# A change to a kernel

A Trainium2 kernel in Tile. Each change is traced through the code before it is run; then its result is given, and at the end why.

## The inputs

From the reference program:

~~~python
D_MODEL = 1024
BATCH = 1
SEQ = 256
DEPTH = 2
CHUNK = 64
Q_BLOCK = 128
ATTN_HEADS = 4
ATTN_WIDTH = D_MODEL // 2
ATTN_HEAD_DIM = ATTN_WIDTH // (2 * ATTN_HEADS)
POOL_WINDOWS = (2, 4, 8, 16)
POOL_GROUPS = len(POOL_WINDOWS)
POOL_WIDTH = D_MODEL // 4
POOL_GROUP_DIM = POOL_WIDTH // POOL_GROUPS
LRU_WIDTH = D_MODEL // 4
LRU_BLOCKS = 4
LRU_BLOCK_DIM = LRU_WIDTH // LRU_BLOCKS
LRU_C = 8.0
CONV_WIDTH = 4
MIX_WIDTH = ATTN_WIDTH + POOL_WIDTH + LRU_WIDTH
IN_WIDTH = 3 * ATTN_WIDTH + POOL_WIDTH + 2 * LRU_WIDTH
IN_SPLITS = (ATTN_WIDTH, 2 * ATTN_WIDTH, 3 * ATTN_WIDTH,
             3 * ATTN_WIDTH + POOL_WIDTH, 3 * ATTN_WIDTH + POOL_WIDTH + LRU_WIDTH)
D_FF = ((8 * D_MODEL // 3 + 127) // 128) * 128
N_EXPERTS = 8
TOP_K = 2
MOE_BLOCK = 256
LN_EPS = 1e-5
HEAD_NORM_EPS = 1e-5
kernel_name = 'hybrid_diffattn_pool_rglru_moe_deepnorm'
~~~

The reference program's inputs, by name, type and shape:

~~~text
x: float32 [1, 256, 1024]
w_in: float32 [2, 1024, 2304]
w_out: float32 [2, 1024, 1024]
attn_lambda: float32 [2, 4, 64]
attn_subln_g: float32 [2, 128]
pool_w: float32 [2, 4, 64, 64]
pool_scale: float32 [2, 256]
conv_w: float32 [2, 4, 256]
conv_b: float32 [2, 256]
lru_wa: float32 [2, 4, 64, 64]
lru_ba: float32 [2, 256]
lru_wi: float32 [2, 4, 64, 64]
lru_bi: float32 [2, 256]
lru_lambda: float32 [2, 256]
ln1_g: float32 [2, 1024]
ln1_b: float32 [2, 1024]
ln2_g: float32 [2, 1024]
ln2_b: float32 [2, 1024]
ffn_w_gate: float32 [1, 1024, 2816]
ffn_w_up: float32 [1, 1024, 2816]
ffn_w_down: float32 [1, 2816, 1024]
router_w: float32 [1, 1024, 8]
moe_w_gate: float32 [1, 8, 1024, 2816]
moe_w_up: float32 [1, 8, 1024, 2816]
moe_w_down: float32 [1, 8, 2816, 1024]
~~~

## The kernel

This version passes the check below. Parts that the changes do not touch are left out, as marked.

~~~python
import math
from contextlib import ExitStack, contextmanager
import concourse.bass as bass
from concourse import mybir
from concourse._compat import with_exitstack
from concourse.masks import make_identity
F32 = mybir.dt.float32
F32R = mybir.dt.float32r
I32 = mybir.dt.int32
AF = mybir.ActivationFunctionType
ALU = mybir.AluOpType
AX = mybir.AxisListType
PSUM = bass.MemoryType.PSUM
P = 128
T = 256
NT = T // P
D = 1024
KD = D // P
DEPTH = 2
HEADS = 4
HD = 64
ATT = 512
LRU_C = 8.0
DFF = 2816
NE = 8
LN_EPS = 1e-5
HEAD_EPS = 1e-5
ALPHA = (2.0 * DEPTH) ** 0.25
NEG = -1.0e30
# ... lines 30 to 43 stand in the diff
    return bass.AP(tensor=ap.tensor, offset=ap.offset + offset, ap=[[0, P], [1, n]])
@with_exitstack
def trunk(ctx, tc, x, w_in, w_out, col_params, row_params, block_params,
          ln1_g, ln1_b, ln2_g, ln2_b, ffn_w_gate, ffn_w_up, ffn_w_down,
          router_w, moe_w_gate, moe_w_up, moe_w_down, out):
    nc = tc.nc
    vec, act, gp, pe = nc.vector, nc.scalar, nc.gpsimd, nc.tensor
    tiny = ctx.enter_context(tc.tile_pool(name="tiny", bufs=1))
    edge = ctx.enter_context(tc.tile_pool(name="edge", bufs=1, side="right"))
    const = ctx.enter_context(tc.tile_pool(name="const", bufs=1))
    rawp = ctx.enter_context(tc.tile_pool(name="rawp", bufs=RAW_BUFS))
    splitp = ctx.enter_context(tc.tile_pool(name="splitp", bufs=SPLIT_BUFS))
    dense = ctx.enter_context(ExitStack())
    mid = dense.enter_context(tc.tile_pool(name="mid", bufs=1))
    midt = dense.enter_context(tc.tile_pool(name="midt", bufs=1))
    mixing = dense.enter_context(ExitStack())
    split2 = mixing.enter_context(tc.tile_pool(name="split2", bufs=SPLIT2_BUFS, side="right"))
    mid2 = mixing.enter_context(tc.tile_pool(name="mid2", bufs=1, side="right"))
    odd2 = mixing.enter_context(tc.tile_pool(name="odd2", bufs=1, side="right"))
    accp = dense.enter_context(tc.tile_pool(name="accp", bufs=4, space=PSUM))
    mmp = dense.enter_context(tc.tile_pool(name="mmp", bufs=3, space=PSUM))
    tpp = dense.enter_context(tc.tile_pool(name="tpp", bufs=1, space=PSUM))
    rings = [rawp] * RAW_BUFS
    splits = [splitp] * SPLIT_BUFS + [split2] * SPLIT2_BUFS
# ... lines 68 to 73 stand in the diff
            pool = rings[taken[0] % len(rings)]
            taken[0] += 1
        raw = pool.tile(shape, F32, tag="raw", name="raw")
        return raw
    def split_tiles(shape):
        pool = splits[parted[0] % len(splits)]
        parted[0] += 1
        hi = pool.tile(shape, F32R, tag="hi", name="hi")
        lo = pool.tile(shape, F32R, tag="lo", name="lo")
        return hi, lo
    def weight(src, halves=False):
# ... lines 85 to 91 stand in the diff
            hi, lo = split_tiles([P, na // 2, nb])
            act.copy(hi, raw[:, s, :])
            with after(hold.pop(0) if len(hold) > 1 else hold[0]):
                last_lo[:] = [vec.tensor_sub(lo, raw[:, s, :], hi.bitcast(F32))]
            parts += [(hi[:, i, :], lo[:, i, :]) for i in range(na // 2)]
        return parts
    def part(w, s):
        return w[0][:, s], w[1][:, s]
    def cols(w, c0, n):
        return w[:, c0:c0 + n].rearrange("(k p) n -> p k n", p=P)
    def rows(w, k0, n):
        return w[k0 * P:(k0 + n) * P, :].rearrange("(k p) n -> p k n", p=P)
    def split_to(hi, lo, src):
        return act.copy(hi, src), vec.tensor_sub(lo, src, hi.bitcast(F32))
    @contextmanager
    def after(*instructions):
        with ExitStack() as st:
            for i in instructions:
                if i is not None:
                    st.enter_context(tc.issue_after(i.ins))
            yield
    def mm3(ps, lhs, rhs, first, last):
        (lh, ll), (rh, rl) = lhs, rhs
        pe.matmul(ps, lh, rh, start=first, stop=False)
        pe.matmul(ps, ll, rh, start=False, stop=False)
        return pe.matmul(ps, lh, rl, start=False, stop=last)
    x_nat = const.tile([P, NT, D], F32, tag="x_nat", name="x_nat")
# ... lines 119 to 121 left out
    base = {nm: 16 + 4 * i for i, nm in enumerate(("conv_b", "ba", "bi", "lam", "psc"))}
# ... lines 123 to 137 left out
    def rsqrt(dst, src, scale, eps, n):
        gp.tensor_scalar(dst, src, float(scale), float(eps), op0=ALU.mult, op1=ALU.add)
        gp.tensor_tensor(dst, dst, expo[:, :n], op=ALU.pow)
    def layer_norm(ln, xs, dst, g_t, b_t):
        st = ln.tile([P, 2, 6], F32, tag="st", name="st", bufs=2)
        for n in range(2):
            vec.bn_stats(st[:, n, :], xs[:, n * 512:(n + 1) * 512])
# ... lines 145 to 148 left out
        for n in range(2):
            s = slice(n * 512, (n + 1) * 512)
            vec.scalar_tensor_tensor(dst[:, s], xs[:, s], mv[:, 0:1], g_t[:, s], op0=ALU.subtract, op1=ALU.mult)
            last = vec.scalar_tensor_tensor(dst[:, s], dst[:, s], rs, b_t[:, s], op0=ALU.mult, op1=ALU.add)
        return last
    def transposed_split(src, hi, lo, t, spare=False):
        for h in range(2):
            pool, tag = (accp, "acc") if spare else (mmp, "mm") if h else (tpp, "tp")
            tp = pool.tile([P, 4, P], F32, tag=tag, name="tp")
            for k in range(4):
                turned = pe.transpose(tp[:, k, :], src[:, (4 * h + k) * P:(4 * h + k + 1) * P], ident)
            s = (slice(None), slice(4 * h, 4 * h + 4), slice(t * P, (t + 1) * P))
            last = split_to(hi[s], lo[s], tp)
        return turned, last
    def gb(g, b, l, g_b=None):
        if g_b is None:
            g_b = raw_tile([P, 2, D])
        nc.sync.dma_start(g_b[:, 0, :], bcast_rows(g, l * D, D))
        nc.sync.dma_start(g_b[:, 1, :], bcast_rows(b, l * D, D))
        return g_b[:, 0, :], g_b[:, 1, :]
    def new_xT():
        return (const.tile([P, KD, T], F32R, tag="xh", name="xh"), const.tile([P, KD, T], F32R, tag="xl", name="xl"))
    def project(src, c0, w=None):
        w = w or weight(cols(src, c0, 256))
        ps = mmp.tile([P, 2, T], F32, tag="mm", name="mm")
        for c in range(2):
            s = slice(c * P, (c + 1) * P)
            for k in range(KD):
                mm3(ps[:, c, :], part(w[k], s), (xT[0][:, k, :], xT[1][:, k, :]), k == 0, k == KD - 1)
        return ps
    def project_rows(ps, w, t):
        tok = slice(t * P, (t + 1) * P)
# ... lines 181 to 188 left out
    def tmp(i, shape, name):
        tile = (odd2 if i in (0, 3, 4, 6, 7) else mid2).tile(shape, F32, tag="t%d" % i, name=name)
# ... lines 191 to 194 left out
    for g, w in enumerate((2, 4, 8, 16)):
        s = slice((g % 2) * 64, (g % 2) * 64 + 64)
# ... lines 197 to 202 left out
    def load_params():
        for j in range(2):
            s = slice(j * 64, (j + 1) * 64)
# ... lines 206 to 211 left out
    def params():
        tp = tpp.tile([P, 4, P], F32, tag="tp", name="tp")
        pe.transpose(tp[:, 0, 0:NPAR], par_rows, ident[0:NPAR, 0:NPAR])
        vec.tensor_copy(par, tp[:, 0, 0:NPAR])
# ... lines 216 to 224 left out
        for n in (15, 13, 11, 9, 7, 5, 3):
            vec.scalar_tensor_tensor(sp["p"], sp["p"], 1.0 / n, sp["q"], op0=ALU.add, op1=ALU.mult)
        vec.scalar_tensor_tensor(sp["p"], sp["p"], 1.0, sp["s"], op0=ALU.add, op1=ALU.mult)
        vec.tensor_scalar(sp["t"], lamc, -1.0, 0.0, op0=ALU.mult, op1=ALU.max)
        vec.scalar_tensor_tensor(sp["p"], sp["p"], 2.0, sp["t"], op0=ALU.mult, op1=ALU.add)
        vec.tensor_scalar_mul(clam, sp["p"], -LRU_C)
    def row_forms():
# ... lines 232 to 234 left out
        vec.reduce_sum(lvs, lvp, axis=AX.X)
        lve = midt.tile([P, DEPTH, 2], F32, tag="ms1", name="lve")
        act.activation(lve, lvs, AF.Exp)
        for l in range(DEPTH):
            lam_init = 0.8 - 0.6 * math.exp(-0.3 * l)
            vec.scalar_tensor_tensor(negl[:, l:l + 1], lve[:, l, 1:2], -lam_init, lve[:, l, 0:1],
                                     op0=ALU.add, op1=ALU.subtract)
            vec.tensor_scalar_mul(gsub[:, l, :], gsub[:, l, :], 1.0 - lam_init)
    def acc_banks():
        return [[accp.tile([P, 512], F32, tag="acc", name="acc") for n in range(2)] for t in range(NT)]
    def rows_times(pa, t, lhs, w, first, last):
        tok = slice(t * P, (t + 1) * P)
        for n in range(2):
            s = slice(n * 512, (n + 1) * 512)
            for k in range(2):
                mm = mm3(pa[t][n], (lhs[0][:, k, tok], lhs[1][:, k, tok]), part(w[k], s), first and k == 0, last and k == 1)
        return mm
    def residual_norm(pa, g_t, b_t, t):
        xs = mid.tile([P, D], F32, tag="pr1%d" % t, name="xs")
        for n in range(2):
            s = slice(n * 512, (n + 1) * 512)
            vec.scalar_tensor_tensor(xs[:, s], x_nat[:, t, s], ALPHA, pa[t][n], op0=ALU.mult, op1=ALU.add)
        return layer_norm(midt, xs, x_nat[:, t, :], g_t, b_t)
    def mixer(l, mixT, then, upcoming):
        S = {}
        v = mid2.tile([P, NT, ATT], F32, tag="v", name="v")
        qT = mid2.tile([P, HEADS, T], F32, tag="qT", name="qT")
        kT = mid2.tile([P, HEADS, T], F32, tag="kT", name="kT")
        pa = []
        def project_values():
            if l == 0:
                return project_first_values()
            w = list(begun)
            for t in range(NT):
# ... lines 269 to 271 left out
                if t == 0:
                    hold[:] = [turn_last(mm)]
                act.copy(v[:, t, :], ps.rearrange("p a b -> p (a b)"))
        def project_first_values():
            nc.sync.dma_start(x_nat[:, 0, :], x[0:P, :])
            warm = tpp.tile([P, 4, P], F32, tag="tp", name="warm")
            for _ in range(WARM):
                pe.transpose(warm[:, 0, :], ident, ident)
            ps = [mmp.tile([P, 2, 256], F32, tag="mm", name="mm") for t in range(NT)]
            _, split = transposed_split(x_nat[:, 0, :], *xT, 0, True)
            with after(*split):
                w = weight(cols(w_in[l], 2 * ATT, 256), True)
            nc.sync.dma_start(x_nat[:, 1, :], x[P:2 * P, :])
            project_rows(ps[0][:, 0, :], w, 0)
            _, split = transposed_split(x_nat[:, 1, :], *xT, 1, True)
# ... lines 287 to 338 left out
        def recurrent_gelu():
            xg = S["xg"]
# ... lines 341 to 346 left out
            vec.scalar_tensor_tensor(gl, gl, 0.5, S["hs"], op0=ALU.mult, op1=ALU.mult)
# ... lines 348 to 355 left out
                    pt = accp.tile([P, hpb, ke], F32, tag="acc", name="sc")
# ... lines 357 to 412 left out
        def heads(b):
            pr, rs = S["pr", b]
            pT = mid2.tile([P, NT, HEADS, P], F32, tag="pT", name="pT")
            for kt in range(b + 1):
                tp = tpp.tile([P, HEADS, P], F32, tag="tp", name="tp")
# ... lines 418 to 444 left out
        def turn_heads(b):
            tok = slice(b * P, (b + 1) * P)
            tp = tpp.tile([P, HEADS, P], F32, tag="tp", name="tp")
# ... lines 448 to 505 left out
        g_t, b_t = gb(ln1_g, ln1_b, l, const.tile([P, 2, D], F32, tag="xl", name="g_b") if l == DEPTH - 1 else None)
        blocks = (0, 2, 4)
        ws = [S.pop(("wo", k0), None) or weight(rows(w_out[l], k0, 2)) for k0 in blocks]
# ... lines 509 to 511 left out
        for t in range(NT):
            for k0, w in zip(blocks, ws):
                if t > 0 and k0 == blocks[-1]:
                    mm = then(0, normed, begun_lo) or mm
                with after(mm if t > 0 else None):
                    mm = rows_times(pa, t, lhs(k0), w, False, k0 == blocks[-1])
            normed = residual_norm(pa, g_t, b_t, t)
        then(1, normed, None)
    def ffn_piece(i):
        return weight(cols((ffn_w_gate, ffn_w_up)[i % 2][0], 256 * (i // 2), 256))
    def dense_ffn(then):
        NCH = DFF // 256
        hTs = {}
        def hT_tile(j):
            ht = mid2.tile([P, 2, 2, T], F32R, tag=("qT", "kT", "v", "pT")[j % 4], name="hT")
            hTs[j] = (ht[:, 0, :, :], ht[:, 1, :, :])
            return hTs[j]
        def up_part(j):
            pg = project(ffn_w_gate[0], 256 * j)
            sg = tmp(j % 2, [P, 2, T], "sg")
            act.activation(sg, pg, AF.Silu)
            pu = project(ffn_w_up[0], 256 * j)
            vec.tensor_mul(sg, pu, sg)
            split_to(*hT_tile(j), sg)
        def rows_part():
            ws = list(begun)
            for t in range(NT):
                for j in range(2):
                    ps = mmp.tile([P, 2, 256], F32, tag="mm", name="mm")
                    for i in (2 * j, 2 * j + 1):
                        if len(ws) == i:
                            ws.append(ffn_piece(i))
                        mm = project_rows(ps[:, i % 2, :], ws[i], t)
# ... lines 545 to 547 left out
        def rows_h(t, j, ps):
            hT = hT_tile(j) if t == 0 else hTs[j]
            sg = tmp(2 + 2 * j + t, [P, 2, P], "sg")
            act.activation(sg, ps[:, 0, :].rearrange("p (a b) -> p a b", a=2), AF.Silu)
            vec.tensor_mul(sg, ps[:, 1, :].rearrange("p (a b) -> p a b", a=2), sg)
            tp = tpp.tile([P, 2, P], F32, tag="tp", name="tp")
            for k in range(2):
                pe.transpose(tp[:, k, :], sg[:, k, :], ident)
            tok = slice(t * P, (t + 1) * P)
            split_to(hT[0][:, :, tok], hT[1][:, :, tok], tp)
        rows_part()
        pa = acc_banks()
        for j in range(2, NCH):
            up_part(j)
            if j < NCH - 1:
                w = weight(rows(ffn_w_down[0], 2 * (j - 2), 2))
                for t in range(NT):
                    rows_times(pa, t, hTs[j - 2], w, j == 2, False)
        g_t, b_t = gb(ln2_g, ln2_b, 0)
        js = range(NCH - 3, NCH)
        ws = [weight(rows(ffn_w_down[0], 2 * j, 2)) for j in js]
        begun[:] = [weight(cols(w_in[1], 2 * ATT + 256 * i, 256)) for i in range(2)]
        begun_lo = last_lo[0]
        mm = None
        for t in range(NT):
            for j, w in zip(js, ws):
                if t > 0 and j == js[-1]:
                    mm = then(0, normed, begun_lo) or mm
                with after(mm if t > 0 else None):
                    mm = rows_times(pa, t, hTs[j], w, False, j == NCH - 1)
            normed = residual_norm(pa, g_t, b_t, t)
        then(1, normed, None)
    def mix_tile():
        return (mid.tile([P, KD, T], F32R, tag="mixh", name="mixh"), mid.tile([P, KD, T], F32R, tag="mixl", name="mixl"))
# ... lines 582 to 586 left out
    def turn_next(t, normed, begun_lo):
        if t == 0:
            xT_next[:] = new_xT()
            with after(begun_lo):
                turned, split = transposed_split(x_nat[:, 0, :], *xT_next, 0)
            marks[:] = [split[1]]
            return turned
        hold[:] = [marks[0], normed]
    def turn_last(mm):
        with after(mm):
# ... lines 597 to 602 left out
    R = lambda nm, shape, dt=F32: tiny.tile(shape, dt, tag="r_" + nm, name="r_" + nm)
# ... lines 604 to 606 left out
    before = mid.tile([P, P], F32, tag="before", name="before")
    gp.memset(before, 1.0)
    gp.affine_select(before, before, pattern=[[1, P]], compare_op=ALU.is_gt, fill=0.0, base=0, channel_multiplier=-1)
    ones = mid.tile([P, P], F32, tag="ones", name="ones")
    gp.memset(ones, 1.0)
    slots = const.tile([P, P], F32, tag="slots", name="slots")
    gp.iota(slots, pattern=[[1, P]], base=1, channel_multiplier=0, allow_small_or_imprecise_dtypes=True)
    lg = R("lg", [P, NT, NE])
    sel = R("sel", [P, NT, NE])
    place = R("place", [P, NT, NE])
    tokens = R("tokens", [P, TINY // 4])[:, 0:NE]
    count = tiny.tile([P, 1], I32, tag="count", name="count")
    xn = []
    def logits(t):
        xr_ = mid.tile([P, KD, P], F32, tag="pr10", name="xr_")
        for h in range(2):
            tp = tpp.tile([P, 4, P], F32, tag="tp", name="tp") if h else mmp.tile([P, 4, P], F32, tag="mm", name="tp")
            for k in range(4):
                mm = pe.transpose(tp[:, k, :], x_nat[:, t, (4 * h + k) * P:(4 * h + k + 1) * P], ident)
            copied = act.copy(xr_[:, 4 * h:4 * h + 4, :], tp)
# ... lines 627 to 630 left out
        act.copy(lg[:, t, :], pl)
# ... lines 632 to 634 left out
    def stay_warm(n, mm):
        with after(mm):
            ps = accp.tile([P, 2, T], F32, tag="acc", name="warm")
            for _ in range(n):
                pe.matmul(ps, mixT[0][:, 0, 0:P], mixT[0][:, 0:2, :], start=True, stop=True)
    def choose(t):
        le = lg[:, t, :, None].to_broadcast([P, NE, NE])
        lj = lg[:, t, None, :].to_broadcast([P, NE, NE])
# ... lines 643 to 645 left out
        vec.tensor_tensor(c1, lj, le, op=ALU.is_gt)
        vec.tensor_tensor(c2, lj, le, op=ALU.is_equal)
        vec.tensor_mul(c2, c2, ltri)
        vec.tensor_add(c1, c1, c2)
        vec.reduce_sum(rank, c1, axis=AX.X)
# ... lines 651 to 655 left out
        return vec.scalar_tensor_tensor(place[:, t, :], p_, 1.0, sel[:, t, :], op0=ALU.add, op1=ALU.mult)
    def route(t, normed, _):
        if t == 0:
            xn.extend(const.tile([P, NT, D], F32R, tag=nm, name="xn") for nm in ("xh", "xl"))
            marks[:] = [normed]
        with after(logits(t)):
            act.copy(xn[0][:, t, :], x_nat[:, t, :])
        with after(normed):
# ... lines 664 to 666 left out
        if t > 0:
            placed = choose(1)
            hold[:] = marks + [placed]
# ... lines 670 to 672 left out
            with after(placed):
                vec.tensor_copy(tokens, pc)
    def widen():
        mixing.close()
        splits[:] = [splitp] * SPLIT_BUFS
        more.append(ctx.enter_context(tc.tile_pool(name="more", bufs=MORE_BUFS, side="right")))
        rings[:] = [rawp] * RAW_BUFS + more * MORE_BUFS
        taken[0] = 0
    more = []
# ... lines 682 to 684 left out
    psA = moe.enter_context(tc.tile_pool(name="psA", bufs=4, space=PSUM))
    psB = moe.enter_context(tc.tile_pool(name="psB", bufs=2, space=PSUM))
    psC = moe.enter_context(tc.tile_pool(name="psC", bufs=1, space=PSUM))
    psD = moe.enter_context(tc.tile_pool(name="psD", bufs=1, space=PSUM))
    mo = moe.enter_context(tc.tile_pool(name="mo", bufs=1))
    acc = x_nat
    mot = moe.enter_context(tc.tile_pool(name="mot", bufs=1))
    M = lambda nm, shape, dt=F32, tag=None: (mo if tag else mot).tile(shape, dt, tag=tag or "m_" + nm, name="m_" + nm)
    halves = M("halves", [P, 2, HALF])
    gp.iota(halves, pattern=[[0, 2], [1, HALF]], base=1, channel_multiplier=0, allow_small_or_imprecise_dtypes=True)
    lower = M("lower", [P, NE, NE])
    gp.memset(lower, 1.0)
    gp.affine_select(lower, lower, pattern=[[1, NE], [-1, NE]], compare_op=ALU.is_gt, fill=0.0, base=0, channel_multiplier=0)
    numbers = M("numbers", [P, NE])
    gp.iota(numbers, pattern=[[1, NE]], base=0, channel_multiplier=0, allow_small_or_imprecise_dtypes=True)
    ranks = M("ranks", [P, NE])
    for i, r in enumerate(RANKS):
        gp.memset(ranks[:, i:i + 1], float(r))
    chosen = M("chosen", [P, NE], I32)
    def places(place_cols, small):
        O = const.tile([P, NT, 2, P], F32R, tag="O", name="O")
        for t in range(NT):
            for j, of_half in enumerate(small):
# ... lines 708 to 729 stand in the diff
                        pe.matmul(ps[:, j, 0:n, :], xn[i][:, t, (k + j) * P:(k + j + 1) * P], O[:, t, :, :],
                                  start=(t == 0), stop=(t == NT - 1))
                if xg is not None:
                    (vec.tensor_copy if i and not wide else act.copy)(xg[i][:, k:k + 2, :], ps[:, :, n - 1, :])
                if xs is not None:
                    part_ = ps[:, :, 0, 0:HALF]
                    act.copy(xs[:, k:k + 2, :], part_) if i == 0 else vec.tensor_add(xs[:, k:k + 2, :], xs[:, k:k + 2, :], part_)
        return xg, xs
    groups = {}
    routed = []
    def begin_group(g):
        first, small = GROUPS[g][0], [SMALL[i] for i in GROUPS[g]]
        cols_ = (routed[0] if g else place)[:, :, first:first + len(small)]
        O, last = places(cols_, small)
        if g == 0:
            hold[-1] = last
        xg, xs = gather(O, small, g == 0)
        groups[g] = [xg, O, xs]
    begin_group(0)
    with after(hold[-1]):
        gate = M("gate", [P, NT, NE])
        nmx = M("nmx", [P, NT])
        vec.tensor_reduce(nmx, lg, axis=AX.X, op=ALU.max, negate=True)
        for t in range(NT):
            act.activation(gate[:, t, :], lg[:, t, :], AF.Exp, bias=nmx[:, t:t + 1])
        vec.tensor_mul(gate, gate, sel)
        den = M("den", [P, NT])
        vec.reduce_sum(den, gate, axis=AX.X)
        vec.reciprocal(den, den)
        vec.tensor_mul(gate, gate, den[:, :, None].to_broadcast([P, NT, NE]))
    small64 = M("small64", [P, NE])
    ends = M("ends", [P, NE], I32)
    def order_experts():
        key = M("key", [P, NE])
        vec.tensor_copy(key, tokens)
        vec.memset(key[:, 0:1], float(2 * T))
        le = key[:, :, None].to_broadcast([P, NE, NE])
        lj = key[:, None, :].to_broadcast([P, NE, NE])
        c1 = M("c1", [P, NE, NE], tag="yh")
        c2 = M("c2", [P, NE, NE], tag="yl")
        rank = M("rank", [P, NE])
        vec.tensor_tensor(c1, lj, le, op=ALU.is_gt)
        vec.tensor_tensor(c2, lj, le, op=ALU.is_equal)
        vec.tensor_mul(c2, c2, lower)
        vec.tensor_add(c1, c1, c2)
        vec.reduce_sum(rank, c1, axis=AX.X)
        vec.tensor_tensor(c1, rank[:, None, :].to_broadcast([P, NE, NE]), ranks[:, :, None].to_broadcast([P, NE, NE]),
                          op=ALU.is_equal)
        at = M("at", [P, NE])
        vec.tensor_mul(c2, c1, numbers[:, None, :].to_broadcast([P, NE, NE]))
        vec.reduce_sum(at, c2, axis=AX.X)
        vec.tensor_copy(chosen, at)
        for src, name in ((place, "place_s"), (gate, "gate_s")):
            to = M(name, [P, NT, NE])
            for t in range(NT):
                vec.tensor_mul(c2, c1, src[:, t, None, :].to_broadcast([P, NE, NE]))
                vec.reduce_sum(to[:, t, :], c2, axis=AX.X)
            routed.append(to)
        vec.tensor_scalar(small64, rank, float(FIRST_SMALL), float(P - HALF), op0=ALU.is_ge, op1=ALU.mult)
        vec.memset(small64[:, 0:1], float(P - HALF))
        vec.tensor_add(at, tokens, small64)
        vec.tensor_copy(ends, at)
        vec.tensor_reduce(key[:, 0:1], at, axis=AX.X, op=ALU.max)
        vec.tensor_copy(count, key[:, 0:1])
    chunks = [(f, min(FC, DFF - f)) for f in range(0, DFF, FC)]
# ... lines 795 to 800 stand in the diff
        kn = 2048 // n
        for k0 in range(0, KD, kn):
# ... lines 803 to 808 stand in the diff
                    for k in ks:
                        for i in range(2):
# ... lines 811 to 816 stand in the diff
        pu = psA.tile([P, FC], F32, tag="gu", name="pu")
        for k0 in range(0, KD, 2):
# ... lines 819 to 829 stand in the diff
        nk = n // P
        tp = psC.tile([P, 4, P], F32, tag="tp", name="tp_h")
        for k in range(nk):
            pe.transpose(tp[:, k, :], hh[:, k * P:(k + 1) * P], ident)
        hs = mo.tile([P, 4, 2, HALF], F32, tag="hs", name="hs")
        act.copy(hs[:, :nk, :, :], tp[:, :nk, :].rearrange("p k (h c) -> p k h c", h=2))
        return hs
# ... lines 837 to 860 stand in the diff
        nk = n // P
        for k0 in range(0, nk, 2):
            w = weight(rows(ws[2], f // P + k0, 2))
            for k in range(2):
                first, last = f + k0 + k == 0, f + (k0 + k + 1) * P == DFF
                halves = [(py[nn], slice(nn * 512, (nn + 1) * 512)) for nn in range(2)]
                for i in range(2):
                    for ps, s in halves:
# ... lines 869 to 916 stand in the diff
            vec.tensor_scalar(nmean[:, t:t + 1], sums[:, t, 0:1], sums[:, t, 1:2], -1.0 / D, op0=ALU.add, op1=ALU.mult)
            act.activation(dev, acc[:, t, :], AF.Square, bias=nmean[:, t:t + 1], accum_out=ssq[:, t:t + 1])
# ... lines 919 to 938 stand in the diff
            xg, _, xs = groups[group_of[i]]
            if SMALL[i]:
                pgu = small_up_part(weights_at(i), xs, f, n, between if now else None)
            else:
                pgu = up_part(weights_at(i), xg, f, n, between if now else None)
            if i == members[-1] and step == [s for s in steps if s[0] == i][-1] and i + 1 < NE:
# ... lines 945 to 972 stand in the diff
        if step == steps[0]:
# ... lines 974 to 1008 stand in the diff
        rsqrt(rs[:, t:t + 1], ssq[:, t:t + 1], 1.0 / D, LN_EPS, 1)
        for n in range(2):
            s = slice(n * 512, (n + 1) * 512)
            vec.scalar_tensor_tensor(normed[:, t, s], acc[:, t, s], nmean[:, t:t + 1], g_t[:, s], op0=ALU.add, op1=ALU.mult)
        for n in range(2):
            s = slice(n * 512, (n + 1) * 512)
            vec.scalar_tensor_tensor(normed[:, t, s], normed[:, t, s], rs[:, t:t + 1], b_t[:, s], op0=ALU.mult, op1=ALU.add)
        for n in range(1 + t):
            w = D // (1 + t)
            (nc.sync, nc.scalar)[n].dma_start(out[t * P:(t + 1) * P, n * w:(n + 1) * w], normed[:, t, n * w:(n + 1) * w])
_INS = ['x', 'w_in', 'w_out', 'col_params', 'row_params', 'block_params', 'ln1_g', 'ln1_b', 'ln2_g', 'ln2_b',
        'ffn_w_gate', 'ffn_w_up', 'ffn_w_down', 'router_w', 'moe_w_gate', 'moe_w_up', 'moe_w_down']
def kernel(**inputs):
    import numpy as _np
    import concourse.bacc as _bacc
    import concourse.tile as _tile
    from concourse.bass_utils import run_bass_kernel_spmd as _run
    nc = _bacc.Bacc("TRN2", target_bir_lowering=False, num_devices=1)
    inputs = {k: _np.asarray(v) for k, v in inputs.items()}
    inputs['col_params'] = _np.concatenate([inputs[k].reshape(-1, P) for k in (
# ... lines 1029 to 1032 left out
    for name in _INS:
        a = _np.ascontiguousarray(inputs[name])
        arrays[f"in_{name}_dram"] = a
        h = nc.dram_tensor(f"in_{name}_dram", a.shape, mybir.dt.from_np(a.dtype), kind="ExternalInput").ap()
        args.append(h.rearrange("b s d -> (b s) d") if name == 'x' else h)
    o = nc.dram_tensor("out_0_dram", (1, T, D), F32, kind="ExternalOutput").ap()
    args.append(o.rearrange("b s d -> (b s) d"))
# ... lines 1040 to 1043 left out
~~~

## The check

Each version is built for the chip and then run in the instruction-level simulator with its race detector on. The run must end, and the outputs must be finite and agree with the reference within bounds. A version can fail by a data race, a semaphore race, a deadlock, NaN or inf, wrong values, a read of memory that it has not written, or a refusal by the build. The simulator fills memory that was never written with NaN and refuses most reads of bytes that still belong to an earlier tile. Tile gives a tile its slot at its first write; tiles of one tag take their slots in the order in which the code first writes them, while other ready work may be reordered; a deadlock over slots is found when the kernel is built.

## Change 1, to the kernel above

~~~diff
--- before.py
+++ after.py
@@ -30,14 +30,15 @@
 FC = 512
 RAW_BUFS = 5
 MORE_BUFS = 8
+EARLY = 6
 SPLIT_BUFS = 6
 SPLIT2_BUFS = 2
 WARM = 12
 FILL = (6, 4, 5)
-RANKS = (0, 1, 5, 2, 6, 3, 7, 4)
+RANKS = (0, 1, 5, 2, 3, 6, 4, 7)
 FIRST_SMALL = 5
 SMALL = tuple(r == 0 or r >= FIRST_SMALL for r in RANKS)
-GROUPS = ((0,), (1,), (2, 3), (4, 5), (6, 7))
+GROUPS = ((0,), (1,), (2, 3), (4,), (5, 6), (7,))
 HALF = 64
 TINY, EDGE = 160, 480
 def bcast_rows(ap, offset, n):
@@ -68,6 +69,7 @@
     parted = [0]
     taken = [0]
     hold = [None]
+    issued = [None]
     last_lo = [None]
     def raw_tile(shape, pool=None):
         if pool is None:
@@ -85,7 +87,7 @@
         _, na, nb = src.shape
         raw = raw_tile([P, na, nb])
         for s in (slice(0, na // 2), slice(na // 2, na)) if halves else (slice(0, na),):
-            nc.sync.dma_start(raw[:, s, :], src[:, s, :])
+            issued[:] = [nc.sync.dma_start(raw[:, s, :], src[:, s, :])]
         parts = []
         for a0 in range(0, na, na // 2):
             s = slice(a0, a0 + na // 2)
@@ -708,22 +710,22 @@
                 last = vec.tensor_scalar(O[:, t, j, :], halves.rearrange("p a b -> p (a b)") if of_half else slots,
                                          place_cols[:, t, j:j + 1], None, op0=ALU.is_equal)
         return O[:, :, 0:len(small), :], last
-    def turn_places(O):
+    def turn_places(O, tag="OT"):
         n = O.shape[2]
-        OT = mo.tile([P, 2, NT, P], F32R, tag="OT", name="OT")
+        OT = mo.tile([P, 2, NT, P], F32R, tag=tag, name="OT")
         tp = psC.tile([P, 2, NT, P], F32, tag="tp", name="tp")
         for j in range(n):
             for t in range(NT):
                 pe.transpose(tp[:, j, t, :], O[:, t, j, :].bitcast(F32), ident)
         act.copy(OT[:, 0:n, :, :], tp[:, 0:n, :, :])
         return OT
-    def gather(O, small, wide=False):
+    def gather(O, small, wide=False, home=None):
         n = len(small)
         xg = None if small[-1] else [mo.tile([P, KD, P], F32R, tag=tag, name="xg") for tag in ("xgh", "xgl")]
         xs = mo.tile([P, KD, HALF], F32, tag="xs", name="xs") if small[0] else None
         for k in range(0, KD, 2):
             for i in range(2):
-                pool, tag = (psA, "gu") if wide else ((psD, "sg"), (psC, "tp"))[i]
+                pool, tag = home or (psA, "gu") if wide else ((psD, "sg"), (psC, "tp"))[i]
                 ps = pool.tile([P, 2, 2, P], F32, tag=tag, name="ps_g")
                 for j in range(2):
                     for t in range(NT):
@@ -795,6 +797,19 @@
     wide = [(f, min(FC, (DFF - f) // 2)) for f in range(0, DFF, 2 * FC)]
     def expert_weights(e):
         return [w[0][bass.ds(e, 1), :, :].rearrange("e a b -> (e a) b") for w in (moe_w_gate, moe_w_up, moe_w_down)]
+    unsplit = [0]
+    def piece(src):
+        _, _, n = src.shape
+        unsplit[0] += 1
+        if len(rings) < unsplit[0] <= len(rings) + EARLY:
+            raw = [splitp.tile([P, n], F32, tag=tag, name="raw_s") for tag in ("hi", "lo")]
+            for k in range(2):
+                issued[:] = [nc.sync.dma_start(raw[k], src[:, k, :])]
+            return raw
+        raw = raw_tile([P, 2, n])
+        issued[:] = [nc.sync.dma_start(raw, src)]
+        return [raw[:, k, :] for k in range(2)]
+    later = []
     def up_part(ws, xg, f, n, between=None):
         pg = psA.tile([P, FC], F32, tag="gu", name="pg")
         pu = psA.tile([P, FC], F32, tag="gu", name="pu")
@@ -803,6 +818,8 @@
             if k0 + kn == KD and between is not None:
                 between()
             for ps, w_ in ((pg, ws[0]), (pu, ws[1])):
+                if later and (k0 > 0 or ps is pu):
+                    later.pop(0)()
                 w = weight(cols(w_[k0 * P:(k0 + kn) * P, :], f, n))
                 for h in range(0, kn, kn // 2):
                     ks = range(h, h + kn // 2)
@@ -811,6 +828,8 @@
                             pe.matmul(ps[:, :n], xg[i][:, k0 + k, :], w[k][0], start=(k0 + k + i == 0), stop=False)
                     for k in ks:
                         pe.matmul(ps[:, :n], xg[0][:, k0 + k, :], w[k][1], start=False, stop=(k0 + k == KD - 1))
+        while later:
+            later.pop(0)()
         return pg, pu
     def small_up_part(ws, xs, f, n, between=None):
         pg = psA.tile([P, FC], F32, tag="gu", name="pg")
@@ -819,11 +838,12 @@
             if k0 + 2 == KD and between is not None:
                 between()
             for ps, w_ in ((pg, ws[0]), (pu, ws[1])):
-                raw = raw_tile([P, 2, 2 * n])
-                nc.sync.dma_start(raw, cols(w_[k0 * P:(k0 + 2) * P, :], f, 2 * n))
+                if later and (k0 > 0 or ps is pu):
+                    later.pop(0)()
+                raw = piece(cols(w_[k0 * P:(k0 + 2) * P, :], f, 2 * n))
                 for k in range(2):
                     for h in range(2):
-                        pe.matmul(ps[h * HALF:(h + 1) * HALF, :n], xs[:, k0 + k, :], raw[:, k, h * n:(h + 1) * n],
+                        pe.matmul(ps[h * HALF:(h + 1) * HALF, :n], xs[:, k0 + k, :], raw[k][:, h * n:(h + 1) * n],
                                   start=(k0 + k == 0), stop=(k0 + k == KD - 1))
         return pg, pu
     def small_turn(n, hh):
@@ -837,24 +857,22 @@
     def small_down_part(ws, py, f, n, hs):
         nk = n // P
         for k0 in range(0, 2 * nk, 2):
-            raw = raw_tile([P, 2, D])
-            nc.sync.dma_start(raw, rows(ws[2], f // P + k0, 2))
+            raw = piece(rows(ws[2], f // P + k0, 2))
             for k in range(k0, k0 + 2):
                 for nn in range(2):
-                    pe.matmul(py[nn * HALF:(nn + 1) * HALF, :], hs[:, k % nk, k // nk, :], raw[:, k - k0, nn * 512:(nn + 1) * 512],
+                    pe.matmul(py[nn * HALF:(nn + 1) * HALF, :], hs[:, k % nk, k // nk, :], raw[k - k0][:, nn * 512:(nn + 1) * 512],
                               start=(f + k == 0), stop=(f + (k + 1) * P == DFF))
     def glu(pg, pu, n):
         sg = mo.tile([P, FC], F32, tag="sg", name="sg")
         act.activation(sg[:, :n], pg[:, :n], AF.Silu)
         vec.tensor_mul(sg[:, :n], pu[:, :n], sg[:, :n])
         return sg
-    def turn(f, n, hh, last=False):
+    def turn(f, n, hh):
         nk = n // P
         tp = psC.tile([P, 4, P], F32, tag="tp", name="tp_h")
         for k in range(nk):
             pe.transpose(tp[:, k, :], hh[:, k * P:(k + 1) * P], ident)
-        tags = ("xgh", "xgl") if last else ("hTh", "hTl")
-        hT = [mo.tile([P, 2, 2, P], F32R, tag=tag, name="hT").rearrange("p a b c -> p (a b) c") for tag in tags]
+        hT = [mo.tile([P, 4, P], F32R, tag=tag, name="hT") for tag in ("hTh", "hTl")]
         split_to(hT[0][:, :nk, :], hT[1][:, :nk, :], tp[:, :nk, :])
         return hT
     def down_part(ws, py, f, n, hT):
@@ -869,48 +887,34 @@
                         pe.matmul(ps, hT[i][:, k0 + k, :], w[k][0][:, s], start=(first and i == 0), stop=False)
                 for ps, s in halves:
                     pe.matmul(ps, hT[0][:, k0 + k, :], w[k][1][:, s], start=False, stop=last)
-    def last_down_part(ws, py, f, hT):
-        raw = raw_tile([P, 2, D])
-        for nn in range(2):
-            s = slice(nn * 512, (nn + 1) * 512)
-            nc.sync.dma_start(raw[:, :, s], rows(ws[2], f // P, 2)[:, :, s])
-        for nn in range(2):
-            s = slice(nn * 512, (nn + 1) * 512)
-            hi, lo = split_tiles([P, 2, 512])
-            split_to(hi, lo, raw[:, :, s])
-            for k in range(2):
-                mm3(py[nn], (hT[0][:, k, :], hT[1][:, k, :]), (hi[:, k, :], lo[:, k, :]), False, k == 1)
     def y_banks():
         return [psB.tile([P, 512], F32, tag="y", name="py") for n in range(2)]
-    def combine(onehot, gate_cols, py, sums=None):
-        for n in range(2):
+    def combine(onehot, gate_cols, py, home=None):
+        def half(n, t):
+            if t == 0:
+                y = [mo.tile([P, 512], F32R, tag=tag, name="y") for tag in ("yh", "yl")]
+                split_to(*y, py[n])
+                parts[n] = y
             s = slice(n * 512, (n + 1) * 512)
-            if sums is not None and n == 1:
-                yf = mo.tile([P, 512], F32, tag="yh", name="yf")
-                act.copy(yf, py[n])
-                parts = [(onehot.bitcast(F32), yf)]
-            else:
-                yh = mo.tile([P, 512], F32R, tag="yh", name="yh")
-                yl = mo.tile([P, 512], F32R, tag="yl", name="yl")
-                split_to(yh, yl, py[n])
-                parts = [(onehot, yh), (onehot, yl)]
-            for t in range(NT):
-                ps = (psD if sums is None else psA).tile([P, 512], F32, tag="sg" if sums is None else "gu", name="ps_c")
-                for i, (o, y) in enumerate(parts):
-                    pe.matmul(ps, o[:, t, :], y, start=(i == 0), stop=(i == len(parts) - 1))
-                vec.scalar_tensor_tensor(acc[:, t, s], ps, gate_cols[:, t, :], acc[:, t, s], op0=ALU.mult, op1=ALU.add,
-                                         accum_out=None if sums is None else sums[:, t, n:n + 1])
-    def small_combine(onehot, gate_cols, py):
+            pool, tag = home or (psD, "sg")
+            ps = pool.tile([P, 512], F32, tag=tag, name="ps_c")
+            for i, y in enumerate(parts[n]):
+                pe.matmul(ps, onehot[:, t, :], y, start=(i == 0), stop=(i == 1))
+            vec.scalar_tensor_tensor(acc[:, t, s], ps, gate_cols[:, t, :], acc[:, t, s], op0=ALU.mult, op1=ALU.add)
+        parts = {}
+        return [lambda n=n, t=t: half(n, t) for n in range(2) for t in range(NT)]
+    def small_combine(onehot, gate_cols, py, sums=None):
         yh = mo.tile([P, 512], F32R, tag="yh", name="yh")
         yl = mo.tile([P, 512], F32R, tag="yl", name="yl")
         split_to(yh, yl, py)
-        for n in range(2):
+        def half(n, t):
             r, s = slice(n * HALF, (n + 1) * HALF), slice(n * 512, (n + 1) * 512)
-            for t in range(NT):
-                ps = psD.tile([P, 512], F32, tag="sg", name="ps_c")
-                for i, y in enumerate((yh, yl)):
-                    pe.matmul(ps, onehot[r, t, :], y[r, :], start=(i == 0), stop=(i == 1))
-                vec.scalar_tensor_tensor(acc[:, t, s], ps, gate_cols[:, t, :], acc[:, t, s], op0=ALU.mult, op1=ALU.add)
+            ps = (psA if sums is not None else psD).tile([P, 512], F32, tag="sg" if sums is None else "gu", name="ps_c")
+            for i, y in enumerate((yh, yl)):
+                pe.matmul(ps, onehot[r, t, :], y[r, :], start=(i == 0), stop=(i == 1))
+            vec.scalar_tensor_tensor(acc[:, t, s], ps, gate_cols[:, t, :], acc[:, t, s], op0=ALU.mult, op1=ALU.add,
+                                     accum_out=None if sums is None else sums[:, t, n:n + 1])
+        return [lambda n=n, t=t: half(n, t) for t in range(NT) for n in range(2)]
     def squares(sums):
         dev = mo.tile([P, D], F32, tag="xgh", name="dev")
         for t in range(NT):
@@ -919,20 +923,49 @@
     sums = mot.tile([P, NT, 2], F32, tag="sums", name="sums")
     nmean = mot.tile([P, NT], F32, tag="nmean", name="nmean")
     ssq = mot.tile([P, NT], F32, tag="ssq", name="ssq")
+    def more_places(e):
+        pg_e = mot.tile([P, 2, NT, 2], F32, tag="pg_e", name="pg_e")
+        for j in range(2):
+            vec.tensor_copy(pg_e[:, 0, :, j:j + 1], place[:, :, bass.ds(e, 1)])
+            vec.tensor_copy(pg_e[:, 1, :, j:j + 1], gate[:, :, bass.ds(e, 1)])
+        O, _ = places(pg_e[:, 0, :, :], (False,))
+        OT = turn_places(O, "xs")
+        xg, _ = gather(O, (False,), home=(psA, "gu"))
+        ws = expert_weights(e)
+        py = y_banks()
+        for f, n in chunks:
+            down_part(ws, py, f, n, turn(f, n, glu(*up_part(ws, xg, f, n), n)))
+        for part_ in combine(OT[:, 0, :, :], pg_e[:, 1, :, 0:1], py, (psA, "gu")):
+            part_()
+    def overflow():
+        most = nc.values_load(count[0:1, 0:1], min_val=0, max_val=T + P - HALF)
+        with tc.If(most > P):
+            kept = list(rings), list(hold)
+            rings[:] = [rawp] * RAW_BUFS
+            hold[:] = [None]
+            vec.tensor_add(place, place, small64[:, None, :].to_broadcast([P, NT, NE]))
+            for r in range(2):
+                vec.tensor_scalar_add(slots, slots, float(P))
+                with tc.For_i(0, NE, 1) as e:
+                    end = nc.values_load(ends[0:1, bass.ds(e, 1)], min_val=0, max_val=T + P - HALF)
+                    with tc.If(end > (r + 1) * P):
+                        more_places(e)
+            rings[:], hold[:] = kept
     group_of = {i: g for g, members in enumerate(GROUPS) for i in members}
     numbered = {0: 0}
     def weights_at(i):
         if i not in numbered:
-            numbered[i] = nc.values_load(chosen[0:1, i:i + 1], engines=[mybir.EngineType.SP], min_val=0, max_val=NE - 1)
+            with after(*issued):
+                numbered[i] = nc.values_load(chosen[0:1, i:i + 1], engines=[mybir.EngineType.SP], min_val=0, max_val=NE - 1)
         return expert_weights(numbered[i])
-    def turn_h(i, f, n, hh, last):
-        return small_turn(n, hh) if SMALL[i] else turn(f, n, hh, last)
+    def turn_h(i, f, n, hh):
+        return small_turn(n, hh) if SMALL[i] else turn(f, n, hh)
     steps = [(i, f, n) for i in range(NE) for f, n in (wide if SMALL[i] else chunks)]
     prev = None
     turned = []
     for step in steps + [None]:
         now = prev
-        between = lambda: turned.append(turn_h(*now, step is None))
+        between = lambda: turned.append(turn_h(*now))
         if step is not None:
             i, f, n = step
             members = GROUPS[group_of[i]]
@@ -945,28 +978,31 @@
                 begin_group(group_of[i] + 1)
         else:
             between()
+            overflow()
         if now is not None:
             i1, f1, n1, _ = now
             g1 = group_of[i1]
             if f1 == 0:
-                py = y_banks()[:1] if SMALL[i1] else y_banks()
+                if i1 == NE - 1:
+                    py = [psD.tile([P, 512], F32, tag="sg", name="py")]
+                else:
+                    py = y_banks()[:1] if SMALL[i1] else y_banks()
                 if i1 == GROUPS[g1][0]:
                     groups[g1][1] = turn_places(groups[g1][1])
-            if step is None:
-                last_down_part(weights_at(i1), py, f1, turned.pop())
-                g_t, b_t = gb(ln2_g, ln2_b, 1, raw_tile([P, 2, D], more[0]))
-            elif SMALL[i1]:
+            if SMALL[i1]:
                 small_down_part(weights_at(i1), py[0], f1, n1, turned.pop())
             else:
                 down_part(weights_at(i1), py, f1, n1, turned.pop())
+            if step is None:
+                g_t, b_t = gb(ln2_g, ln2_b, 1, raw_tile([P, 2, D], more[0]))
             if step is None or step[0] != i1:
                 onehot = groups[g1][1][:, i1 - GROUPS[g1][0], :, :]
                 gate_cols = routed[1][:, :, i1:i1 + 1]
-                if SMALL[i1]:
-                    small_combine(onehot, gate_cols, py[0])
-                else:
-                    combine(onehot, gate_cols, py, None if step else sums)
+                later[:] = small_combine(onehot, gate_cols, py[0], None if step else sums) if SMALL[i1] else combine(onehot, gate_cols, py)
                 if step is None:
+                    for part_ in later:
+                        part_()
+                    later.clear()
                     squares(sums)
         if step is not None:
             prev = (i, f, n, glu(*pgu, n))
@@ -974,35 +1010,6 @@
             order_experts()
             for t in range(NT):
                 act.activation(acc[:, t, :], x_nat[:, t, :], AF.Copy, scale=ALPHA)
-    def more_places(e):
-        pg_e = mot.tile([P, 2, NT, 2], F32, tag="pg_e", name="pg_e")
-        for j in range(2):
-            vec.tensor_copy(pg_e[:, 0, :, j:j + 1], place[:, :, bass.ds(e, 1)])
-            vec.tensor_copy(pg_e[:, 1, :, j:j + 1], gate[:, :, bass.ds(e, 1)])
-        O, _ = places(pg_e[:, 0, :, :], (False,))
-        OT = turn_places(O)
-        xg, _ = gather(O, (False,))
-        ws = expert_weights(e)
-        py = y_banks()
-        for f, n in chunks:
-            down_part(ws, py, f, n, turn(f, n, glu(*up_part(ws, xg, f, n), n)))
-        combine(OT[:, 0, :, :], pg_e[:, 1, :, 0:1], py)
-    def overflow():
-        most = nc.values_load(count[0:1, 0:1], min_val=0, max_val=T + P - HALF)
-        with tc.If(most > P):
-            rings[:] = [rawp] * RAW_BUFS
-            hold[:] = [None]
-            vec.tensor_add(place, place, small64[:, None, :].to_broadcast([P, NT, NE]))
-            for r in range(2):
-                vec.tensor_scalar_add(slots, slots, float(P))
-                with tc.For_i(0, NE, 1) as e:
-                    end = nc.values_load(ends[0:1, bass.ds(e, 1)], min_val=0, max_val=T + P - HALF)
-                    with tc.If(end > (r + 1) * P):
-                        more_places(e)
-            for t in range(NT):
-                vec.reduce_sum(sums[:, t, :], acc[:, t, :].rearrange("p (a b) -> p a b", a=2), axis=AX.X)
-            squares(sums)
-    overflow()
     normed = const.tile([P, NT, D], F32, tag="xh", name="normed")
     rs = mot.tile([P, NT], F32, tag="rs", name="rs")
     for t in range(NT):
~~~

### Trace

1. The diff, in order.
- Constants: `EARLY = 6`; `RANKS`, and with it `SMALL` and `GROUPS`, are rearranged.
- `issued` records the last weight DMA on `nc.sync`.
- `turn_places` takes a tag; `gather` takes `home` and alters the expression that picks its PSUM pool.
- `piece` loads small-expert weights into a raw tile, or into `splitp` tags `hi`/`lo`.
- `later` is popped in `up_part` and `small_up_part`.
- `small_down_part` uses `piece`; `turn` loses its `last` form; `last_down_part` goes.
- `combine` and `small_combine` return closures. `small_combine` gains `sums` and psA.
- `more_places` and `overflow` move before the step loop; `overflow()` is called in the last trip.
- `weights_at` orders its load after `issued`.
- The last expert's `py` moves to psD tag `sg`.

2. Constants. `SMALL` becomes (T, F, T, F, F, T, F, T). The groups' `small` tuples are (T), (F), (T,F), (F), (T,F), (T). In `gather`, `small[-1]` and `small[0]` cover each of them: group 5 gets `xs` only, and expert 7 goes through `small_up_part`, which reads `xs`. Expert 6 is full-width and is last in its group, so it has `xg`. The tables agree.

3. `piece`. `len(rings)` is 13 after `widen` (5 rawp plus 8 more). Pieces 14 to 19 take `splitp` tiles `[P, n]` with n up to 1024, so 4096 bytes. The existing `hi` tiles from `weight` hold half of a [P, na, nb] raw, 1024 fp32 for the 2048-element raws, so also 4096 bytes. Six such pairs fill six slots in order, and later `hi`/`lo` tiles wait for their readers. Both forms index as `raw[k][:, ...]`, matching the changed matmuls.

4. `later`. Is every closure run before its tiles are replaced? For a full-width expert, `later` holds four closures, set when `step` is the next expert's first. On the next trip `up_part` with n=512 has kn=4, k0 in 0, 4, and two `ps` each: three pops, then `while later` drains the fourth. `small_up_part` has k0 = 0, 2, 4, 6 and two `ps`, hence seven chances for four closures. `turn_places` and `y_banks` for the next expert come after that call in the same trip, so `OT` and the `y` banks are still live when read. In `combine`, n=1's `yh`/`yl` come after both n=0 uses. The order holds.

5. `weights_at`. `chosen` is written in `order_experts()`, called at `steps[0]`, and the first number is loaded on a later expert. `issue_after` adds only an edge behind a DMA already issued. Nothing circular arises there.

6. The last expert. Wide steps for expert 7 start at f = 0, 1024, 2048 with n = 512, 512, 384. On trip (7, 1024), `now` is (7, 0), so `i1 == NE - 1` and `py = [psD.tile([P, 512], F32, tag="sg", name="py")]`. Expert 6's `ps_c` on that tag have drained in the preceding `small_up_part`. `small_down_part` then writes `py`, taking the single slot of psD (`bufs=1`). Trip (7, 2048) writes it again for f1=1024.

7. On trip `None`, `between()` runs, then `overflow()`, and only then `small_down_part` for f1=2048 and `small_combine`, whose `split_to(yh, yl, py)` is the last reader of `py`. So `py` is live across the whole of `overflow`. Does anything inside `overflow` need psD tag `sg`?

8. Uses inside `more_places`. `combine(..., py, (psA, "gu"))` picks `pool, tag = home or (psD, "sg")`, hence psA. `up_part` uses psA, `turn` and `turn_places` psC, `y_banks` psB. `gather(O, (False,), home=(psA, "gu"))` leaves `wide=False`. Its line is `pool, tag = home or (psA, "gu") if wide else ((psD, "sg"), (psC, "tp"))[i]`.

9. Python binds the conditional more loosely than `or`: the line reads `(home or (psA, "gu")) if wide else (...)[i]`. With `wide` False, `home` is never looked at. For i=0 the pool is psD, tag `sg`. So `ps_g` in `more_places` asks for the slot that `py` holds.

10. Could `py` be released first by reordering? Its release needs the last `small_down_part` matmuls and the `split_to` into `yh`, `yl`. Those tiles are from `mo`, bufs=1, tags `yh`/`yl`. `combine` inside the conditional block writes tiles of the same tags earlier in the code, and tiles of one tag are first written in code order. So the `split_to` must follow the block's `combine`, which depends on `xg`, which depends on `ps_g`. The `piece` of f1=2048 likely draws on raw slots used inside the block.

11. The cycle: `ps_g` waits for `py`'s release; the release waits for `split_to`; that waits for the block's `yh`; that waits for `ps_g`. The block is traced whether or not `most > P` at run time, and its contents are scheduled as one unit, so the inputs do not matter. The slot allocation meets this during the build.

12. Remaining places. `turn_places(O, "xs")` needs 2·2·128·4 = 2048 bytes, and `xs` is 8·64·4 = 2048; expert 7's last read of `xs` precedes `overflow`. Its `OT` stays untouched under tag `OT`. The `O` rewritten in `overflow` was already turned on trip (7, 1024). `sums` is now written after the overflow additions to `acc`, by the `accum_out` of all four halves, so moving `squares` is sound. `rings` and `hold` are restored from `kept`.

13. Weighing: the deferred combines, the new piece tiles and the reordered experts close. The psD conflict is certain on every schedule, since `home` is dropped by operator precedence while expert 7's `py` fills psD's only slot. The forecast is a slot deadlock found when the kernel is built.

Verdict before the run: it deadlocks (chance of passing: 4 in 100).

### Result

The version deadlocked.

~~~text
DeadlockException: Deadlock detected!
Tile ps_g_9151 (needed by I-9106, BassTileConditionalBlock from kernel.py::942) is waiting for a slot of tag 'sg' of pool 'psD' (bufs=1); all of that tag's slots are held by py_8969.
If the tiles on a line above must be live at the same time, raise bufs= for their tag or give some of them another tag.
  line 1047, in kernel: with _tile.TileContext(nc, schedule_with_timeline_sim=True) as tc:
~~~

## Trying a fix

Steps 7 to 11 found it: `ps_g_9151`, inside conditional block I-9106, asks for psD's one `sg` slot (bufs=1), held by `py_8969`. A repair can let `home` override both branches, as `combine` already does; parentheses around the conditional supply that.

~~~diff
--- before.py
+++ after.py
@@ -726,5 +726,5 @@
         for k in range(0, KD, 2):
             for i in range(2):
-                pool, tag = home or (psA, "gu") if wide else ((psD, "sg"), (psC, "tp"))[i]
+                pool, tag = home or ((psA, "gu") if wide else ((psD, "sg"), (psC, "tp"))[i])
                 ps = pool.tile([P, 2, 2, P], F32, tag=tag, name="ps_g")
                 for j in range(2):
~~~

All eight `ps_g` tiles of `more_places` now rotate through psA's four `gu` slots, whose earlier `pg` and `pu` were read by `glu` before `overflow`. Nothing in the block then takes psD, and `py` keeps its bank and partial sum. The group gathers keep their pools. The remaining risk is a second fault hidden by the build stop, such as `hs`, `py` or the expert's register living across the conditional loop; their tags are not reused there, so passing is likely. Chance of passing: 83 in 100.

The patched version passed the check.

The pass confirms that the parentheses keep `ps_g` off psD and that the build orders the block while `py` waits; the patched version was not run on a chip. It does not show whether `most > P` held, so the block's additions to `acc` may not have run. The patch cures the fault for the check and takes back no part of the change. `combine`'s selector has no conditional and needs no mending.

## Why change 1 failed

The deciding rule is that a slot of a bufs=1 tag passes on only after the last read of its holder, and that tiles of one tag are first written in code order; the check states the second part. The precedence is Python's. Before the change `overflow()` ran after the step loop and every `py` lay in psB, so the psD arm of `gather` met no live tile there.

On a chip. The build stops while the instructions are being ordered, so no program exists and nothing reaches a chip.

The trace in hindsight. Step 9 decided it: with `wide` False, "`home` is never looked at"; steps 7 and 10 supply the live `py` and the cycle. Recounted and right: 13 rings, pieces 14 to 19, widths 512, 512, 384, three pops in `up_part`, seven chances in `small_up_part`, 2048 bytes each for `OT` and `xs`. Step 10's aside that the last `piece` "draws on raw slots used inside the block" was not counted in the trace. Counted from `taken[0] = 0` in `widen`, 265 raw tiles come before `overflow` and 66 are traced in it, so the three tail pieces take rings 6, 7 and 8, which are all `more`, and the aside does not hold. That count assumes that no left-out line takes a raw tile after `widen`; the cycle does not rest on it. The first result did not test the claims of steps 3, 4 and 12; the patched version passed with them in place, though no run tested any of them alone.

To carry over. When a block is moved into the lifetime of a tile, check which pool and tag each allocation in the block really takes, and whether any slot of that tag is held by a tile whose last use must come after the block. Parse an `a or b if c else d` selector with the flags its caller passes.
